# A change to a kernel

A Trainium2 kernel in Tile. Each change is traced through the code before it is run; then its result is given, and at the end why.

## The inputs

From the reference program:

~~~python
D_MODEL = 1024
BATCH = 1
SEQ = 1024
DEPTH = 1
PLE_DIM = 256
CONV_HEADS = 8
CONV_HEAD_DIM = 64
CONV_WIDTH = CONV_HEADS * CONV_HEAD_DIM
CONV_K = 3
MLA_HEADS = 8
Q_LORA = 256
KV_LORA = 128
QK_NOPE = 64
QK_ROPE = 32
V_HEAD = 64
MLA_WIDTH = MLA_HEADS * V_HEAD
D_MIX = CONV_WIDTH + MLA_WIDTH
D_IN = 3 * CONV_WIDTH + Q_LORA + KV_LORA + QK_ROPE
D_FF = 2816
FFN_CONV_K = 3
Q_BLOCK = 128
ROPE_THETA = 10000.0
EPS = 1e-6
kernel_name = "hybrid_shortconv_mla_convffn_ple"
_first_inputs = setup_inputs
_narrow_inputs = setup_inputs
~~~

The reference program's inputs, by name, type and shape:

~~~text
x: float32 [1, 1024, 1024]
p: float32 [1, 1, 1024, 256]
norm_mix_g: float32 [1, 1024]
w_in: float32 [1, 1024, 1952]
conv_w: float32 [1, 3, 512]
q_norm_g: float32 [1, 256]
w_uq: float32 [1, 256, 768]
kv_norm_g: float32 [1, 128]
w_ukv: float32 [1, 128, 1024]
w_o: float32 [1, 1024, 1024]
norm_ffn_g: float32 [1, 1024]
w_up: float32 [1, 1024, 5632]
ffn_conv_w: float32 [1, 3, 5632]
ffn_conv_b: float32 [1, 5632]
w_down: float32 [1, 2816, 1024]
ple_norm_g: float32 [1, 1024]
w_ple_gate: float32 [1, 1024, 1024]
w_ple_proj: float32 [1, 256, 1024]
final_norm_g: float32 [1024]
~~~

## The kernel

This version passes the check below. Parts that the changes do not touch are left out, as marked.

~~~python
from contextlib import ExitStack
import concourse.bass as bass
import concourse.tile as tile
from concourse import mybir
from concourse._compat import with_exitstack
F32 = mybir.dt.float32
FR = mybir.dt.float32r
I32 = mybir.dt.int32
AF = mybir.ActivationFunctionType
ALU = mybir.AluOpType
AX = mybir.AxisListType
P = 128
S = 1024
D = 1024
H = 8
NC_ = D // P
NFF = 22
EPS = 1e-6
SCALE = 96.0 ** -0.5
GROUPS = [3, 3, 3, 3, 3, 3, 4]
POOLW = 256
# ... lines 22 to 30 stand in the diff
    tt = nc.vector.tensor_tensor
    ptt = nc.gpsimd.tensor_tensor
    stt = nc.vector.scalar_tensor_tensor
    ctx.enter_context(tc.manual_schedule(engines={mybir.EngineType.PE}))
    def pool(name, side, bufs=1):
        st = ExitStack()
        p = st.enter_context(tc.tile_pool(name=name, bufs=bufs, side=side, reuse_waits="tile"))
        return p, st.close
    const, const_done = pool("const", "left")
    wp, wp_done = pool("wp", "left", 2)
    tmp, tmp_done = pool("tmp", "left", 4)
    pst = ExitStack()
    ps = pst.enter_context(tc.tile_pool(name="ps", bufs=2, space=bass.MemoryType.PSUM, reuse_waits="tile"))
    ps_done = pst.close
    dram = ctx.enter_context(tc.tile_pool(name="dram", bufs=1, space=bass.MemoryType.DRAM))
    f = lambda t: t.bitcast(F32)
    HALF = [slice(0, 512), slice(512, 1024)]
    tpool = [tmp]
    def ft(dt=F32, shape=None):
        return tpool[0].tile(shape or [P, S], dt, name="tmp")
    def big():
        return ps.tile([P, S], F32, name="big")
    smallf = [lambda: ps.tile([P, 512], F32, name="small", bufs=4)]
    def small():
        return smallf[0]()
    def halves(p):
        return [p[:, s] for s in HALF]
    def pieces(acc):
        if isinstance(acc, list):
            return [(acc[i], HALF[i]) for i in range(2)]
        return [(acc, slice(0, S))]
    clock = [0.0]
    later = []
    def defer(us, fn):
        later.append((clock[0] + us, len(later), fn))
    def tick(us):
        clock[0] += us
        while True:
            due = [x for x in later if x[0] <= clock[0]]
            if not due:
                return
            x = min(due)
            later.remove(x)
            x[2]()
    def flush():
        while later:
            x = min(later)
            later.remove(x)
# ... lines 79 to 84 stand in the diff
    onesr = const.tile([P, P], FR, name="onesr")
    nc.vector.memset(f(onesr), 1.0)
    eps = const.tile([P, 1], F32, name="eps")
    nc.vector.memset(eps, EPS)
    warm = const.tile([P, 1], F32, name="warm")
    act(out=warm, in_=eps, func=AF.Copy)
    def vc(i):
        return vec[:, i:i + 1]
    def load_raw(src, n=1024, eng=None):
        raw = wp.tile([P, n], F32, name="wraw", bufs=3)
        (eng or nc.sync).dma_start(out=raw, in_=src)
        return raw
    loeng = [nc.gpsimd]
    def load_unit(src, n=1024, to=None):
        raw = load_raw(src, n)
        wh, wl = to or (wp.tile([P, n], FR, name="whi"), wp.tile([P, n], FR, name="wlo"))
        act(out=wh, in_=raw, func=AF.Copy)
        loeng[0].tensor_tensor(out=wl, in0=raw, in1=f(wh), op=ALU.subtract)
        return wh, wl
    tiny = []
    def gemm(acc, wh, wl, xh, xl, first, last, sl=HALF, more=False):
        hv = acc if isinstance(acc, list) else halves(acc)
        for w, x, a, z in ((wh, xh, first, False), (wh, xl, False, False), (wl, xh, False, last)):
            for p, s in zip(hv, sl):
                mm(p, w, x[:, s], start=a, stop=z, skip_group_check=more)
                for fn in tiny[0:2]:
                    fn()
                del tiny[0:2]
        tick(0.00127 * sum(x.stop - x.start for x in sl))
    def blocks(acc, w, base, xh, xl, ks, n):
        for k in ks:
            c = slice((base + k) * P, (base + k) * P + P)
            gemm(acc, w[0][:, c], w[1][:, c], xh[k], xl[k], k == 0, k == n - 1)
    def unit_gemm(u, xh, xl, acc=None):
        w = load_unit(wun[u])
# ... lines 120 to 122 left out
    def rsqrt(y, v, t):
# ... lines 124 to 126 left out
        ts(out=yi, in0=yi, scalar1=-1.0, scalar2=float(0x5F3759DF), op0=ALU.mult, op1=ALU.add)
        for _ in range(3):
            act(out=t, in_=y, func=AF.Square)
            stt(out=t, in0=t, scalar=-0.5, in1=v, op0=ALU.mult, op1=ALU.mult)
            stt(out=y, in0=t, scalar=1.5, in1=y, op0=ALU.add, op1=ALU.mult)
    def rbc(ss, dim, r, wait, then, gap=0.5, sh=None, sl=None):
        n = ss.shape[1]
        sh = sh or ft(FR)[:, 0:n]
        sl = sl or ft(FR)[:, 0:n]
        nc.vector.tensor_copy(out=sh, in_=ss)
        tt(out=sl, in0=ss, in1=f(sh), op=ALU.subtract)
        q = ft()[:, 0:n]
        parts = [slice(c, min(c + 512, n)) for c in range(0, n, 512)]
        def part(i):
# ... lines 141 to 144 left out
            act(out=ss[:, s], in_=p, func=AF.Identity, scale=1.0 / dim, bias=eps)
# ... lines 146 to 148 left out
            else:
                then(r)
        defer(wait, lambda: part(0))
    def keep(n):
        p = small()
        for _ in range(n):
            mm(p, onesr, hh[0][:, 0:512], start=True, stop=True)
    def rbc_last(sums, dim, then):
        n = sums[0].shape[1] // P
        p8 = small()
        for t in range(n):
            for i, ss in enumerate(sums):
                mm(p8[:, t:t + 1], ss[:, t * P:t * P + P], ones, start=i == 0, stop=i == len(sums) - 1)
        v, y, t = [const.tile([P, n], F32, name=m) for m in ("rv", "ry", "rt")]
        nc.vector.tensor_scalar(out=v, in0=p8[:, 0:n], scalar1=1.0 / dim, scalar2=EPS, op0=ALU.mult, op1=ALU.add)
        act(out=t, in_=v, func=AF.Sqrt)
        nc.vector.reciprocal(out=y, in_=t)
        stt(out=t, in0=y, scalar=-0.5, in1=y, op0=ALU.mult, op1=ALU.mult)
        tt(out=t, in0=t, in1=v, op=ALU.mult)
        stt(out=y, in0=t, scalar=1.5, in1=y, op0=ALU.add, op1=ALU.mult)
        keep(5)
        p = small()[:, 0:n * P]
        for t in range(n):
            mm(p[:, t * P:t * P + P], y[:, t:t + 1].to_broadcast([P, P]), ident, start=True, stop=True)
        then(p)
    def norm(sh, sl, dim):
# ... lines 175 to 178 left out
        def first():
            p8.append(small())
            for t in range(n):
                for i, z in enumerate((sh, sl)):
                    tiny.append(lambda t=t, i=i, z=z: mm(p8[0][:, 2 * t:2 * t + 2], z[t // 4][:, t % 4 * P:t % 4 * P + P], onesr[:, 0:2], start=i == 0, stop=i == 1))
        def root():
            while tiny:
                tiny.pop(0)()
            v, y, t = [const.tile([P, 8], F32, name=m, bufs=2)[:, 0:n] for m in ("nv", "ny", "nt")]
            yh, yl = [const.tile([P, 8], FR, name=m, bufs=2)[:, 0:n] for m in ("nyh", "nyl")]
            ts(out=v, in0=p8[0][:, 0:2 * n:2], scalar1=1.0 / dim, scalar2=EPS, op0=ALU.mult, op1=ALU.add)
            yi = y.bitcast(I32)
            ts(out=yi, in0=v.bitcast(I32), scalar1=1, scalar2=None, op0=ALU.logical_shift_right)
            ts(out=yi, in0=yi, scalar1=-1.0, scalar2=float(0x5F3759DF), op0=ALU.mult, op1=ALU.add)
            for _ in range(3):
                vt(out=t, in0=y, in1=y, op=ALU.mult)
                stt(out=t, in0=t, scalar=-0.5, in1=v, op0=ALU.mult, op1=ALU.mult)
                stt(out=y, in0=t, scalar=1.5, in1=y, op0=ALU.add, op1=ALU.mult)
            nc.vector.tensor_copy(out=yh, in_=y)
            vt(out=yl, in0=y, in1=f(yh), op=ALU.subtract)
            ys.extend((yh, yl))
        rs = []
        def second():
            for t in range(n):
                if t % 4 == 0:
                    rs.append(small()[:, 0:min(4, n - t) * P])
                c = t % 4 * P
                for i, y in enumerate(ys):
                    tiny.append(lambda p=rs[-1][:, c:c + P], y=y[:, t:t + 1], i=i: mm(p, y.to_broadcast([P, P]), identr, start=i == 0, stop=i == 1))
        return first, root, second, rs
    def conv3(src, w, bias):
        t = ft()
        if bias is None:
            act(out=t, in_=src, func=AF.Copy, scale=vc(w + 1))
        else:
            act(out=t, in_=src, func=AF.Identity, scale=vc(w + 1), bias=vc(bias))
        stt(out=t[:, 1:S], in0=src[:, 0:S - 1], scalar=vc(w), in1=t[:, 1:S], op0=ALU.mult, op1=ALU.add)
        stt(out=t[:, 0:S - 1], in0=src[:, 1:S], scalar=vc(w + 2), in1=t[:, 0:S - 1], op0=ALU.mult, op1=ALU.add)
        return t
    def split(src, hi, lo, eng=None):
        nc.scalar.copy(out=hi, in_=src)
        (eng or nc.gpsimd).tensor_tensor(out=lo, in0=src, in1=f(hi), op=ALU.subtract)
    def split_gain(x, g, hi, lo):
        act(out=hi, in_=x, func=AF.Copy, scale=g)
        stt(out=lo, in0=x, scalar=g, in1=f(hi), op0=ALU.mult, op1=ALU.subtract)
    def square_acc(ss, x, first, eng=None):
        if first:
            act(out=ss, in_=x, func=AF.Square)
        else:
            q = ft()[:, 0:x.shape[1]]
            act(out=q, in_=x, func=AF.Square)
            (eng or nc.gpsimd).tensor_tensor(out=ss, in0=ss, in1=q, op=ALU.add)
    def times(out_, acc, b):
        for p, s in pieces(acc):
            tt(out=out_[:, s], in0=p, in1=b[:, s], op=ALU.mult)
    latp, lat_done = pool("latp", "left")
    hp, h_done = pool("hp", "right")
    rawp, raw_done = pool("rawp", "right")
    qh = [latp.tile([P, S], FR, name=f"qh{i}") for i in range(2)]
    ql = [latp.tile([P, S], FR, name=f"ql{i}") for i in range(2)]
    kvh = latp.tile([P, S], FR, name="kvh")
    kvl = latp.tile([P, S], FR, name="kvl")
    T = latp.tile([P, S], F32, name="ropet")
    kth = [latp.tile([P, S], FR, name=f"kth{i}") for i in range(3)]
    ktl = [latp.tile([P, S], FR, name=f"ktl{i}") for i in range(3)]
    hh = [hp.tile([P, S], FR, name=f"hh{c}") for c in range(NC_)]
    hl = [hp.tile([P, S], FR, name=f"hl{c}") for c in range(NC_)]
# ... lines 246 to 250 left out
    for _ in range(8):
        mm(pkr[1], onesr, hl[7][:, 0:512], start=True, stop=True)
    for c in range(NC_):
        raw = load_raw(wlat[c], 448)
        x = ft()
        if c == 0:
            for s in HALF:
                nc.sync.dma_start(out=x[:, s], in_=xT[c][:, s])
        else:
            nc.sync.dma_start(out=x, in_=xT[c])
        if c == 1:
            nc.sync.dma_start(out=ident, in_=cst[:, S:S + P])
        wh = wp.tile([P, 512], FR, name="whi")
        wl = wp.tile([P, 384], FR, name="wlo")
        nc.vector.tensor_copy(out=wh[:, 0:384], in_=raw[:, 0:384])
        nc.vector.tensor_copy(out=wh[:, 448:512], in_=raw[:, 384:448])
        if c == 0:
            for s in HALF:
                nc.vector.tensor_scalar(out=hh[c][:, s], in0=x[:, s], scalar1=vc(V_MIX), scalar2=None, op0=ALU.mult)
            for s in HALF:
                stt(out=hl[c][:, s], in0=x[:, s], scalar=vc(V_MIX), in1=f(hh[c])[:, s], op0=ALU.mult, op1=ALU.subtract)
        else:
            split_gain(x, vc(V_MIX + c), hh[c], hl[c])
        tt(out=wl, in0=raw[:, 0:384], in1=f(wh)[:, 0:384], op=ALU.subtract)
        tt(out=wh[:, 384:448], in0=raw[:, 384:448], in1=f(wh)[:, 448:512], op=ALU.subtract)
# ... lines 276 to 280 left out
        for h in range(2):
            mm(pkr[h], wh[:, 384:512], hh[c][:, HALF[h]], start=a, stop=False)
        for h in range(2):
            mm(pkr[h], wh[:, 384:512], hl[c][:, HALF[h]], start=False, stop=z)
        tick(0.87)
    nc.sync.dma_start(out=T, in_=cst[:, 0:S])
# ... lines 287 to 290 left out
    nc.scalar.copy(out=rawq[1], in_=pq[1])
    krt = ft()
    for h in range(2):
        s = HALF[h]
        nc.scalar.copy(out=rawkv[:, s], in_=pkv[h])
        nc.scalar.copy(out=krt[64:128, s], in_=pkr[h][0:64])
        tt(out=rawkr[64:128, s], in0=pkr[h][64:128], in1=krt[64:128, s], op=ALU.add)
    def lat_norm(rows, dim, g, his, los):
        for i, t in enumerate(rows):
            square_acc(ss, t, i == 0)
        def then(r):
            for i, t in enumerate(rows):
                stt(out=t, in0=t, scalar=vc(g + i), in1=r, op0=ALU.mult, op1=ALU.mult)
                split(t, his[i], los[i])
        r = rawp.tile([P, S], F32, name="rbc")
        defer(14.0, lambda: rbc(ss, dim, r, 10.0, then, sh=kth[1], sl=kth[2]))
    r1 = [None]
    def lat_q():
        for t in rawq:
            ptt(out=t, in0=t, in1=r1[0], op=ALU.mult)
        lat_norm(rawq, 256, V_Q, qh, ql)
    def lat_kv():
        ptt(out=rawkv, in0=rawkv, in1=r1[0], op=ALU.mult)
        lat_norm([rawkv], 128, V_KV, [kvh], [kvl])
    def k_split(b, r, c, src):
        act(out=kth[b][r, c], in_=src, func=AF.Copy, scale=SCALE)
        stt(out=ktl[b][r, c], in0=src, scalar=SCALE, in1=f(kth[b])[r, c], op0=ALU.mult, op1=ALU.subtract)
    def lat_kr():
        tt(out=rawkr[64:128], in0=rawkr[64:128], in1=r1[0][64:128], op=ALU.mult)
        tt(out=rawkr[64:128], in0=rawkr[64:128], in1=T[64:128], op=ALU.mult)
        sw = ft()
        nc.scalar.copy(out=sw[64:96], in_=rawkr[96:128])
        nc.scalar.copy(out=sw[96:128], in_=rawkr[64:96])
        tt(out=sw[64:128], in0=sw[64:128], in1=rawkr[64:128], op=ALU.add)
        k_split(0, slice(64, 128), slice(0, S), sw[64:128])
# ... lines 326 to 331 left out
        defer(42, lat_kv)
        defer(80, lat_kr)
    rbc(ss, D, hp.tile([P, S], F32, name="rbc"), 6.0, set_r1)
    ycp, yc_done = pool("ycp", "left")
    yh, yl = [], []
    for b in range(4):
        pc = unit_gemm(U_CONV + 3 * b, hh, hl)
        t0 = ft()
        times(t0, pc, r1[0])
        pg = unit_gemm(U_CONV + 3 * b + 1, hh, hl)
        ptt(out=t0, in0=t0, in1=r1[0], op=ALU.mult)
        tt(out=t0, in0=pg, in1=t0, op=ALU.mult)
# ... lines 344 to 350 stand in the diff
        yh.append(a)
        yl.append(z)
    flush()
    raw_done()
    h_done()
    yp, y_done = pool("yp", "right")
    atp, at_done = pool("atp", "right")
    YH = [yp.tile([P, S], FR, name=f"ymh{i}") for i in range(4)]
    YL = [yp.tile([P, S], FR, name=f"yml{i}") for i in range(4)]
    V = [atp.tile([P, H, P], FR, name=f"v{k}") for k in range(8)]
    kwh = atp.tile([P, 512], FR, name="kwh")
    kwl = atp.tile([P, 512], FR, name="kwl")
    raw = load_raw(wukv)
    vwh = atp.tile([P, 512], FR, name="vwh")
    vwl = atp.tile([P, 512], FR, name="vwl")
    nc.scalar.copy(out=vwh, in_=raw[:, 512:1024])
    ptt(out=vwl, in0=raw[:, 512:1024], in1=f(vwh), op=ALU.subtract)
    nc.scalar.copy(out=kwh, in_=raw[:, 0:512])
    ptt(out=kwl, in0=raw[:, 0:512], in1=f(kwh), op=ALU.subtract)
    def v_chunk(k):
        c = slice(k * P, k * P + P)
# ... lines 372 to 376 left out
        nc.scalar.copy(out=V[k][:, :, 0:64], in_=p3)
        tt(out=V[k][:, :, 64:128], in0=p3, in1=f(V[k])[:, :, 0:64], op=ALU.subtract)
        tick(0.65)
    def k_pair(h, n):
        p = small()
        c = slice(h * 64, h * 64 + P)
        gemm([p], kwh[:, c], kwl[:, c], kvh, kvl, True, True, [HALF[n]])
        for i in range(2):
            k_split((h + i) % 3, slice(0, 64), HALF[n], p[i * 64:i * 64 + 64])
    uq = [None]
    def q_head(h, n):
        if h % 2 == 0 and n == 0:
            uq[0] = load_unit(wuq[h // 2], 512)
        if n == 0:
            qT[h] = [atp.tile([P, S], FR, name=m, bufs=2) for m in ("qth", "qtl")]
        p = small()
        s = HALF[n]
        wh, wl = uq[0]
        for k in range(2):
            c = slice(k * 256 + (h % 2) * P, k * 256 + (h % 2) * P + P)
            gemm([p], wh[:, c], wl[:, c], qh[k], ql[k], k == 0, k == 1, [s])
        q = ft()[:, 0:512]
        tt(out=q, in0=p, in1=T[:, s], op=ALU.mult)
        split(q, qT[h][0][:, s], qT[h][1][:, s])
    qT = {}
    x1d = dram.tile([NC_, P, S], F32, name="x1d")
    oc = {}
    ow = {}
    def out_conv(d, ks):
        if d % 2 == 0 and ks[0] == 0:
            ow[d // 2] = load_unit(wun[U_OC + d // 2])
# ... lines 408 to 410 left out
        if ks[-1] == 3:
            x = ft()
            nc.sync.dma_start(out=x, in_=xT[d])
            for p, s in pieces(oc[d]):
                tt(out=x[:, s], in0=p, in1=x[:, s], op=ALU.add)
            nc.sync.dma_start(out=x1d[d], in_=x)
    NT = 8 * H
    E_ = {}
    PT = {}
    def scores(i):
        h = i // 8
        c = slice(i % 8 * P, i % 8 * P + P)
# ... lines 423 to 425 left out
        for s in HALF:
            mm(p[:, s], qa[:, c], ka[:, s], start=True, stop=False)
        for s in HALF:
            mm(p[:, s], qa[:, c], kz[:, s], start=False, stop=False)
        for s in HALF:
            mm(p[:, s], qz[:, c], ka[:, s], start=False, stop=True)
        m = const.tile([P, 1], F32, name="mx", bufs=4)
        su = const.tile([P, 1], F32, name="sm", bufs=4)
        nc.vector.tensor_reduce(m, p, AX.X, ALU.max, negate=True)
        e = ft()
# ... lines 436 to 438 left out
        if i % 8 in ACTN:
            act(out=e[:, 0:w], in_=e[:, 0:w], func=AF.Copy, scale=su)
        else:
            nc.vector.tensor_scalar(out=e[:, 0:w], in0=e[:, 0:w], scalar1=su, scalar2=None, op0=ALU.mult)
        if POOLW:
            nc.gpsimd.tensor_scalar(out=e[:, w:S], in0=e[:, w:S], scalar1=su, scalar2=None, op0=ALU.mult)
        E_[i] = e
        tick(1.3)
    def transposes(i):
        if i % 2 == 0:
            PT[i // 2] = (ptp.tile([P, 8, 256], FR, name="pth"), ptp.tile([P, 8, 256], FR, name="ptl"))
        pth, ptl = PT[i // 2]
        e = E_.pop(i)
        qs = slice(i % 2 * P, i % 2 * P + P)
        for g in range(2):
            t = small().rearrange("p (k q) -> p k q", q=P)
            for k in range(4):
                nc.tensor.transpose(t[:, k, :], e[:, (g * 4 + k) * P:(g * 4 + k) * P + P], ident)
            ks = slice(g * 4, g * 4 + 4)
# ... lines 458 to 464 stand in the diff
        for k in range(8):
            if k < 7:
                mm(o, V[k][:, h, :], pth[:, k, :], start=k == 0, stop=False)
            mm(o[0:64], V[k][:, h, 0:64], ptl[:, k, :], start=False, stop=False)
# ... lines 469 to 475 stand in the diff
        ptt(out=YL[h // 2][b, c], in0=y[b], in1=f(YH[h // 2])[b, c], op=ALU.subtract)
        tick(1.75)
    out_conv(0, [0, 1, 2])
    out_conv(1, [0, 1, 2])
    for k in range(2):
        v_chunk(k)
        out_conv(k, [3])
    for d in range(2, NC_):
        if d == 7:
            scores(0)
        out_conv(d, [0, 1, 2, 3])
        if d == 7:
            scores(1)
        v_chunk(d)
        if d in (3, 4):
            k_pair(0, d - 3)
        if d in (4, 5):
# ... lines 493 to 500 stand in the diff
        if i % 2 == 0 and i >= 2:
            values(i // 2 - 1)
        if i % 8 in (0, 1) and h % 2 == 1 and h < H - 1:
# ... lines 504 to 509 stand in the diff
    xt, xt_done = pool("xt", "left", 18)
# ... lines 511 to 516 stand in the diff
    late = [bt(F32) for c in range(4)]
    x1 += [[bt(F32), late[c]] for c in range(4)]
    for d in range(NC_):
        for x, s in zip(x1[d], HALF):
            nc.sync.dma_start(out=x, in_=x1d[d][:, s])
    x2d = dram.tile([NC_, P, S], F32, name="x2d")
    accs = {}
    ws = {}
    def out_mla(d, ks):
        if d % 2 == 0 and ks[0] == 0:
            ws[d // 2] = load_unit(wun[U_OM + d // 2])
        if d not in accs:
            accs[d] = [small(), small()] if d in (2, 7) else big()
        blocks(accs[d], ws[d // 2], d % 2 * 4, YH, YL, ks, 4)
# ... lines 531 to 541 stand in the diff
            q = ss if d == 0 else ft()
            for p, x, s in zip(accs[d] if isinstance(accs[d], list) else halves(accs[d]), x1[d], HALF):
                tt(out=x, in0=p, in1=x, op=ALU.add)
                act(out=q[:, s], in_=x, func=AF.Square)
# ... lines 546 to 585 stand in the diff
             5: ("s1", "t1"), 6: ("s2", "t2"), 7: ("s3", "t3")}
    BANK = {1: 0, 2: 0, 6: 1, 7: 1, 4: 1, 5: 2, 3: 2}
    FIRST = (1, 6, 5)
    class Unit:
        def __init__(self, a, bs, read):
            self.a, self.bs, self.read, self.banks = a, bs, read, {}
        def step(self, i, read=True):
            m = BANK[i]
            if i in FIRST:
                self.banks[m] = bank()
            p = self.banks[m]
            wh, wl = self.a[TERMS[i][0]]
            n = len(self.bs)
            for k, b in enumerate(self.bs):
                c = slice(k * P, k * P + P)
                xh, xl = b[TERMS[i][1]]
                gemm([p], wh[:, c], wl[:, c], xh, xl, i in FIRST and k == 0, k == n - 1, FULL, i not in FIRST)
            if read:
                self.got(i)
        def got(self, i):
            self.read(i, self.banks[BANK[i]])
    held = [None]
    def run(unit):
        for i in (1, 6, 5, 2, 7, 3):
            unit.step(i)
            if i == 1 and held[0]:
                held[0].step(4)
        held[0] = unit
# ... lines 614 to 669 stand in the diff
        acc = [bank(), bank()]
        w, base = (wj[0], d * 256) if d < 4 else (wj[d // 2 - 1], d % 2 * 256)
        for k in range(2):
            c = slice(base + k * P, base + k * P + P)
            gemm(acc, w[0][:, c], w[1][:, c], ph[k][0], ph[k][1], k == 0, k == 1)
            if k == 0 and between:
                between()
        t = ft()
        for p, s in pieces(acc):
# ... lines 679 to 706 stand in the diff
            else:
                post.append(fn)
        def gate():
            tpool[0] = tmpb
            t = conv3(ag, V_FW + 6 * c, V_FB + 2 * c)
            act(out=t, in_=t, func=AF.Silu)
            out_.append(t)
        def up():
            tpool[0] = tmpb
            t = conv3(au, V_FW + 6 * c + 3, V_FB + 2 * c + 1)
            tt(out=t, in0=out_[0], in1=t, op=ALU.mult)
            nc.sync.dma_start(out=gud[c], in_=t)
        return Unit(a, bs, read)
    post = [], []
    u0 = up_unit(0, None, post[0])
    weights = []
    dve_order.enter_context(tc.manual_schedule(engines={mybir.EngineType.DVE}))
    sq, sh = ft(), halves(ft(FR))
    for p, x, s in zip(accs[7], x1[7], HALF):
# ... lines 726 to 731 stand in the diff
        tt(out=z, in0=ss[:, s], in1=f(h), op=ALU.subtract)
    ps_done()
    pb = ctx.enter_context(tc.tile_pool(name="pb", bufs=8, space=bass.MemoryType.PSUM, reuse_waits="tile"))
    def bank():
# ... lines 736 to 811 stand in the diff
        run(up_unit(c))
    run_last()
    tmpb_done()
# ... lines 815 to 820 stand in the diff
    x1 = [xp.tile([P, S], F32, name=f"x{c}") for c in range(NC_)]
    gp, g_done = pool("gp", "right", 12)
    gt = lambda: gp.tile([P, S], FR, name="gu")
    hh, hl, wg = [], [], []
    def gate_unit():
        d = len(wg)
        wg.append(load_unit(wun[U_GATE + d], to=(gt(), gt()) if d < 6 else None))
    col = 0
    c0 = 0
    for g, n in enumerate(GROUPS):
        last = g == len(GROUPS) - 1
        gu = []
        for k in range(n):
            y = ft()
            nc.sync.dma_start(out=y, in_=gud[c0 + k])
            gu.append((gt(), gt()))
# ... lines 837 to 843 stand in the diff
                w = load_unit(wdn[:, col:col + 2 * n * P], 2 * n * P)
                col += 2 * n * P
            if d == 0:
                p01 = [[bank(), bank()] for _ in range(2)]
                for i in range(2):
                    blocks(p01[i], w, i * n, gh, gl, range(2), n)
            p = p01[d] if d < 2 else [bank(), bank()]
            blocks(p, w, d % 2 * n, gh, gl, range(2 if d < 2 else 0, n), n)
            for q, s in pieces(p):
                tt(out=x1[d][:, s], in0=q, in1=x1[d][:, s], op=ALU.add)
            if last:
                hh.append(xp.tile([P, S], FR, name=f"hh{d}"))
                hl.append(xp.tile([P, S], FR, name=f"hl{d}"))
                split_gain(x1[d], vc(V_PLE + d), hh[d], hl[d])
                if d in (1, 3, 5):
                    gate_unit()
        c0 += n
# ... lines 861 to 867 left out
    def gate_evac(i, d, pg, pj):
        a, b = PARTS[i]
        s = slice(a, b)
        gz = ft()
        g, z = gz[:, 0:b - a], gz[:, 512:512 + b - a]
        tt(out=g, in0=pg, in1=r3[0][:, s], op=ALU.mult)
# ... lines 874 to 876 left out
        tt(out=z, in0=pj, in1=g, op=ALU.mult)
        tt(out=x1[d][:, s], in0=x1[d][:, s], in1=z, op=ALU.add)
        if b == S and d >= 6:
            tt(out=z, in0=x1[d][:, s], in1=x1[d][:, s], op=ALU.mult)
            last_sq.append(z)
        elif d == 0:
            act(out=sf[i], in_=x1[d][:, s], func=AF.Square)
        else:
            act(out=g, in_=x1[d][:, s], func=AF.Square)
            tt(out=sf[i], in0=sf[i], in1=g, op=ALU.add)
        if b == S and d in (0, 1, 4):
            act(out=x1[d][:, s], in_=x1[d][:, s], func=AF.Copy, scale=vc(V_FIN + d))
    def set_r3(r):
        r3[0] = r
        while gate_pend:
            gate_evac(*gate_pend.pop(0))
    def final(i):
        a, b = PARTS[i]
        def put(d, o, r):
            stt(out=o, in0=x1[d][:, a:b], scalar=vc(V_FIN + d), in1=r, op0=ALU.mult, op1=ALU.mult)
        def put_late(d, r):
            o = x1[d][:, a:b]
            put(d, o, r)
            nc.sync.dma_start(out=out[d][:, a:b], in_=o)
        def run(r):
# ... lines 902 to 905 left out
            rs = tl.tile([P, b - a], F32, name="rf")
            nc.scalar.copy(out=rs, in_=r)
            for i, (d0, d1) in enumerate(((2, 3), (0, 5), (1, 6), (4, 7))):
                o = ft(F32, [P, 2, b - a])
                for j, d in enumerate((d0, d1)):
                    if d in (0, 1, 4):
                        ptt(out=o[:, j], in0=x1[d][:, a:b], in1=rs, op=ALU.mult)
                    else:
                        put(d, o[:, j], r)
# ... lines 915 to 918 left out
    for d in range(NC_):
        square_acc(ss, x1[d], d == 0, nc.vector)
    rbc(ss, D, xp.tile([P, S], F32, name="rbc"), 16.0, set_r3)
    for i, (a, b) in enumerate(PARTS):
        s = slice(a, b)
        ps2 = []
        for d in range(NC_):
# ... lines 926 to 928 left out
            pj = tl.tile([P, 512], F32, name="pj", bufs=4)[:, 0:b - a]
            nc.sync.dma_start(out=pj, in_=pjd[d][:, s])
            def gate(pg, w, ks):
                for k in ks:
                    c = slice(k * P, k * P + P)
                    gemm([pg], w[0][:, c], w[1][:, c], hh[k], hl[k], k == 0, k == NC_ - 1, [s])
            if i == d == 0:
                for j in range(2):
                    ps2.append(bank())
                    gate(ps2[j], wg[j], range(7))
            if i == 0 and d < 2:
                pg = ps2[d]
                gate(pg, w, [7])
            else:
                pg = bank()[:, 0:b - a]
                gate(pg, w, range(8))
            if r3[0] is None:
                gate_pend.append((i, d, pg, pj))
# ... lines 947 to 975 left out
def kernel(**inputs):
# ... lines 977 to 981 left out
    def chunks(w):
        return w.reshape(-1, P, w.shape[1])
    def unit(w):
        return np.ascontiguousarray(chunks(w).transpose(1, 0, 2)).reshape(P, -1)
    def units_dk(w, per):
        k, n = w.shape[0] // P, w.shape[1] // P
        t = w.reshape(k, P, n // per, per, P).transpose(2, 1, 3, 0, 4)
        return [t[i].reshape(P, -1) for i in range(n // per)]
    w_in, w_o, w_up, w_dn = a["w_in"][0], a["w_o"][0], a["w_up"][0], a["w_down"][0]
    us = []
    for b in range(4):
        for o in (0, 1024, 512):
# ... lines 994 to 1002 stand in the diff
        dn += units_dk(w_dn[c0 * P:(c0 + n) * P], 2)
        c0 += n
    for d in range(NC_):
        us.append(unit(a["w_ple_gate"][0][:, d * P:d * P + P]))
    us += units_dk(a["w_ple_proj"][0], 4)
    def swap(w):
        return cat([w[..., 16:32], w[..., 0:16]], -1)
    kr = w_in[:, 1920:1952]
    wlat = cat([w_in[:, 1536:1952], swap(kr)], 1).reshape(NC_, P, 448)
    uq = a["w_uq"][0].reshape(2, P, H, 96)
    uq = cat([uq, swap(uq[..., 64:96])], -1)
    uq = uq.reshape(2, P, 4, 256).transpose(2, 1, 0, 3).reshape(4, P, 512)
    ukv = a["w_ukv"][0].reshape(P, H, 2, 64).transpose(0, 2, 1, 3).reshape(P, 1024)
    def col(v):
        return v.reshape(-1, P).T
    def convw(w):
        n = w.shape[1] // P
        return w.reshape(3, n, P).transpose(2, 1, 0)
    fw = convw(a["ffn_conv_w"][0]).reshape(P, 2, NFF, 3).transpose(0, 2, 1, 3).reshape(P, -1)
    fb = col(a["ffn_conv_b"][0]).reshape(P, 2, NFF).transpose(0, 2, 1).reshape(P, -1)
    vecs = cat([col(a["norm_mix_g"][0]), col(a["norm_ffn_g"][0]), col(a["ple_norm_g"][0]),
                col(a["final_norm_g"]), col(a["q_norm_g"][0]), col(a["kv_norm_g"][0]),
                convw(a["conv_w"][0]).reshape(P, -1), fw, fb], 1)
    arrs = {
        "xT": a["x"][0].T.reshape(NC_, P, S),
# ... lines 1028 to 1033 stand in the diff
        "vecs": vecs,
        "cst": _constants(),
    }
    nc = bacc.Bacc("TRN2", target_bir_lowering=False, num_devices=1, dynamic_dma_scratch_size=1024)
    arrays, args = {}, []
    for k, v in arrs.items():
        v = np.ascontiguousarray(v)
        assert v.dtype == np.float32
        arrays[f"in_{k}_dram"] = v
        args.append(nc.dram_tensor(f"in_{k}_dram", v.shape, F32, kind="ExternalInput").ap())
    args.append(nc.dram_tensor("out_0_dram", (NC_, P, S), F32, kind="ExternalOutput").ap())
    with tile.TileContext(nc, schedule_with_timeline_sim=True) as tc:
        tile_block(tc, *args)
    r = run_bass_kernel_spmd(nc, [arrays], core_ids=[0])
    o = r.results[0]["out_0_dram"]
    return np.ascontiguousarray(o.reshape(D, S).T).reshape(1, S, D)
~~~

## The check

Each version is built for the chip and then run in the instruction-level simulator with its race detector on. The run must end, and the outputs must be finite and agree with the reference within bounds. A version can fail by a data race, a semaphore race, a deadlock, NaN or inf, wrong values, a read of memory that it has not written, or a refusal by the build. The simulator fills memory that was never written with NaN and refuses most reads of bytes that still belong to an earlier tile. Tile gives a tile its slot at its first write; tiles of one tag take their slots in the order in which the code first writes them, while other ready work may be reordered; a deadlock over slots is found when the kernel is built.

## Change 1, to the kernel above

~~~diff
--- before.py
+++ after.py
@@ -22,9 +22,10 @@
 ACTN = (0, 3, 6)
 V_MIX, V_FFN, V_PLE, V_FIN, V_Q, V_KV, V_CW, V_FW, V_FB = 0, 8, 16, 24, 32, 34, 35, 47, 179
 NV = 223
-U_CONV, U_OC, U_OM, U_UP, U_GATE, U_PROJ = 0, 12, 16, 20, 64, 72
+U_CONV, U_OC, U_OM, U_GATE, U_PROJ = 0, 12, 16, 20, 28
+A11, A12, A21, A22 = range(4)
 @with_exitstack
-def tile_block(ctx, tc, xT, pT, wlat, wun, wdn, wuq, wukv, vecs, cst, out):
+def tile_block(ctx, tc, xT, pT, wlat, wun, wup, wdn, wuq, wukv, vecs, cst, out):
     nc = tc.nc
     mm = nc.tensor.matmul
     act = nc.scalar.activation
@@ -79,6 +80,8 @@
             x[2]()
     vec = const.tile([P, NV], F32, name="vec")
     nc.scalar.dma_start(out=vec, in_=vecs)
+    neg = vec[:, V_FW:V_FB].rearrange("p (c j) -> p c j", j=6)[:, :, 3:6]
+    nc.vector.tensor_scalar(out=neg, in0=neg, scalar1=-1.0, scalar2=None, op0=ALU.mult)
     ident = const.tile([P, P], F32, name="ident")
     ones = const.tile([P, 1], F32, name="ones")
     nc.vector.memset(ones, 1.0)
@@ -344,7 +347,9 @@
         t1 = conv3(t0, V_CW + 3 * b, None)
         ptt(out=t1, in0=t1, in1=r1[0], op=ALU.mult)
         pb = unit_gemm(U_CONV + 3 * b + 2, hh, hl)
-        tt(out=t1, in0=pb, in1=t1, op=ALU.mult)
+        bc = ft()
+        nc.scalar.copy(out=bc, in_=pb)
+        tt(out=t1, in0=bc, in1=t1, op=ALU.mult)
         a = ycp.tile([P, S], FR, name=f"ych{b}")
         z = ycp.tile([P, S], FR, name=f"ycl{b}")
         split(t1, a, z)
@@ -458,7 +463,7 @@
             nc.scalar.copy(out=pth[:, ks, qs], in_=t)
             tt(out=ptl[:, ks, qs], in0=t, in1=f(pth)[:, ks, qs], op=ALU.subtract)
         tick(0.87)
-    def values(j):
+    def values(j, yt=None):
         h = j // 4
         pth, ptl = PT.pop(j)
         o = small()[:, 0:256]
@@ -469,7 +474,7 @@
         mm(o, V[7][:, h, :], pth[:, 7, :], start=False, stop=True)
         b = slice(h % 2 * 64, h % 2 * 64 + 64)
         c = slice(j % 4 * 256, j % 4 * 256 + 256)
-        y = yp.tile([P, 256], F32, name="yt", bufs=3)
+        y = yt or atp.tile([P, 256], F32, name="yt", bufs=3)
         nc.scalar.copy(out=y[b], in_=o[64:128])
         tt(out=y[b], in0=o[0:64], in1=y[b], op=ALU.add)
         nc.gpsimd.tensor_copy(out=YH[h // 2][b, c], in_=y[b])
@@ -493,8 +498,28 @@
             q_head(0, d - 4)
     yc_done()
     ptp, pt_done = pool("ptp", "left", 2)
+    wsum = [{m: dram.tile([2, P, 512], F32, name=f"w{m}_{b}") for m in ("s1", "s2", "s3", "s4")} for b in range(NFF // 2)]
+    dmas = []
+    for b0, b1 in ((0, 6), (6, 11)):
+        for m, src in (("s1", A21), ("s2", A11), ("s3", A11), ("s4", A12), ("s1", A22), ("s3", A21), ("s2", "s1"), ("s4", "s2")):
+            for b in range(b0, b1):
+                dmas.append((wsum[b], m, src, b))
+    def add_blocks(n):
+        for _ in range(min(n, len(dmas))):
+            w, m, src, b = dmas.pop(0)
+            o = w[m].rearrange("c p n -> p c n")
+            i = (w[src] if isinstance(src, str) else wup[2 * b:2 * b + 2, src]).rearrange("c p n -> p c n")
+            if m in seen[b]:
+                nc.gpsimd.dma_start(out=o, in_=i, accum_op=ALU.add)
+            else:
+                nc.sync.dma_start(out=o, in_=i)
+            seen[b].add(m)
+    seen = [set() for _ in wsum]
+    dma_order = ExitStack()
+    dma_order.enter_context(tc.manual_schedule(engines={mybir.EngineType.Pool, mybir.EngineType.SP}))
     for i in range(NT):
         h = i // 8
+        add_blocks(2)
         if i + 2 < NT:
             scores(i + 2)
         transposes(i)
@@ -504,6 +529,7 @@
             k_pair(h + 1, i % 8)
         if i % 8 in (2, 4) and h < H - 1:
             q_head(h + 1, i % 8 // 2 - 1)
+    dma_order.close()
     at_done()
     pt_done()
     lat_done()
@@ -511,6 +537,11 @@
     sp, s_done = pool("sp", "left")
     tmpb, tmpb_done = pool("tmpb", "left", 4)
     rr = sp.tile([P, S], F32, name="rr")
+    bxp, bx_done = pool("bx", "right")
+    b1 = lambda: bxp.tile([P, 512], FR, name="b1", bufs=24)
+    identr = b1()[:, 0:P]
+    nc.scalar.copy(out=identr, in_=ident)
+    wjt = [(b1(), b1()) for _ in range(2)]
     bt = lambda dt=FR: xt.tile([P, 512], dt, name="xt")
     sl = [bt() for _ in range(2)]
     x1 = [[bt(F32), bt(F32)] for c in range(4)]
@@ -531,11 +562,48 @@
     loeng[0] = nc.vector
     out_mla(0, [0, 1, 2])
     out_mla(1, [0, 1, 2])
-    values(NT // 2 - 1)
+    values(NT // 2 - 1, ft()[:, 0:256])
     out_mla(2, [0, 1, 2])
     ss = ft()
     ph, wj = [], []
     dve_order = ExitStack()
+    low = [None]
+    bs = [{} for _ in range(4)]
+    y1, y2 = x1[0:4], x1[4:8]
+    def behind(fn):
+        if low[0]:
+            low[0]()
+        low[0] = fn
+    def diff(o, p, q):
+        tt(out=o, in0=p, in1=q, op=ALU.subtract)
+    def put(src, h, z, sign=1.0):
+        if sign > 0:
+            nc.scalar.copy(out=h, in_=src)
+            behind(lambda: diff(z, src, f(h)))
+        else:
+            act(out=h, in_=src, func=AF.Copy, scale=sign)
+            behind(lambda: stt(out=z, in0=src, scalar=sign, in1=f(h), op0=ALU.mult, op1=ALU.subtract))
+        return h, z
+    def gain(c):
+        for x in x1[c]:
+            act(out=x, in_=x, func=AF.Copy, scale=vc(V_FFN + c))
+    def put_1(k):
+        bs[k]["b11"] = put(y1[k][0], b1(), b1())
+        diff(y1[k][0], y1[k][1], y1[k][0])
+        bs[k]["t1"] = put(y1[k][0], b1(), b1())
+    def put_3(k):
+        diff(y1[k][1], y1[k][1], y2[k][1])
+        bs[k]["t3"] = put(y1[k][1], b1(), b1())
+    def put_b21(k):
+        bs[k]["b21"] = put(y2[k][0], b2s[k][0][:, T1S], b2s[k][1][:, T1S])
+    def put_b22(k):
+        bs[k]["b22"] = put(y2[k][1], b2s[k][0][:, T2S], b2s[k][1][:, T2S], -1.0)
+    def put_t2(k):
+        diff(y2[k][1], y2[k][1], y1[k][0])
+        bs[k]["t2"] = put(y2[k][1], bt(), bt())
+    def put_t4(k):
+        diff(y2[k][0], y2[k][0], y2[k][1])
+        bs[k]["t4"] = put(y2[k][0], bt(), bt())
     for d in range(NC_):
         out_mla(d, [3] if d < 3 else [0, 1, 2, 3])
         if d < 7:
@@ -546,40 +614,38 @@
                 nc.sync.dma_start(out=x2d[d][:, s], in_=x)
             if d:
                 tt(out=ss, in0=ss, in1=q, op=ALU.add)
+            gain(d)
+        if d in (4, 5, 6):
+            put_1(d - 4)
+            put_3(d - 4)
+            behind(None)
         if d in (3, 4):
             raw = load_raw(pT[d - 3])
             ph.append((tmpb.tile([P, S], FR, name="tmp"), tmpb.tile([P, S], FR, name="tmp")))
             split(raw, *ph[-1], nc.vector)
         if d == 5:
             wj.append(load_unit(wun[U_PROJ]))
-    y_done()
+    b2s = [[yp.tile([P, S], FR, name=f"y{m}{k}") for m in ("mh", "ml")] for k in range(4)]
     T1S, T2S = HALF
-    def stationary(g, u, n, mid, mk, later):
-        lo, hi = slice(0, n), slice(n, 2 * n)
+    def stationary(g, u, s14, s23, later):
         a = {}
+        w2 = lambda m: wp.tile([P, S], FR, name=m)
+        mid = lambda n: sp.tile([P, n * 512], FR, name=f"wm{n}", bufs=6 if n == 2 else 4)
         def put(names, src, h, z, eng):
             nc.scalar.copy(out=h, in_=src)
             eng.tensor_tensor(out=z, in0=src, in1=f(h), op=ALU.subtract)
             for i, m in enumerate(names):
-                c = slice(i * n, i * n + n)
+                c = slice(i * 512, i * 512 + 512)
                 a[m] = (h[:, c], z[:, c])
-        w2 = lambda m: wp.tile([P, 2 * n], FR, name=m)
-        put(["a11", "a12"], g, w2("whi"), w2("wlo"), nc.vector)
-        s14, s23 = mk("s14"), mk("s23")
-        def sums():
-            tt(out=s14[:, lo], in0=u[:, lo], in1=u[:, hi], op=ALU.add)
-            tt(out=s23[:, lo], in0=s14[:, lo], in1=g[:, lo], op=ALU.subtract)
-            tt(out=s14[:, hi], in0=g[:, hi], in1=s23[:, lo], op=ALU.subtract)
-            tt(out=s23[:, hi], in0=g[:, lo], in1=u[:, lo], op=ALU.subtract)
-            put(["s1", "s4"], s14, mid(2), mid(2), nc.vector)
-        def rest():
-            put(["s2", "s3"], s23, mid(2), mid(2), nc.vector)
-            put(["a22"], u[:, hi], mid(1), mid(1), nc.gpsimd)
+        steps = [lambda: put(["a11", "a12"], g, w2("whi"), w2("wlo"), nc.vector),
+                 lambda: put(["s1", "s4"], s14, mid(2), mid(2), nc.vector),
+                 lambda: put(["s2", "s3"], s23, mid(2), mid(2), nc.vector),
+                 lambda: put(["a22"], u, mid(1), mid(1), nc.gpsimd)]
         if later is None:
-            sums()
-            rest()
+            for fn in steps:
+                fn()
         else:
-            later.extend((sums, rest))
+            later.extend(steps)
         return a
     FULL = [slice(0, 512)]
     TERMS = {1: ("a11", "b11"), 2: ("a12", "b21"), 3: ("s4", "b22"), 4: ("a22", "t4"),
@@ -614,56 +680,8 @@
     def run_last():
         held[0].step(4)
         held[0] = None
-    bxp, bx_done = pool("bx", "right")
     pjd = dram.tile([NC_, P, S], F32, name="pjd")
     gud = dram.tile([NFF, P, S], F32, name="gud")
-    b1 = lambda: bxp.tile([P, 512], FR, name="b1", bufs=24)
-    b2 = lambda: bxp.tile([P, S], FR, name="b2", bufs=8)
-    identr = b1()[:, 0:P]
-    nc.scalar.copy(out=identr, in_=ident)
-    wjt = [(b1(), b1()) for _ in range(2)]
-    low = [None]
-    bs = [{} for _ in range(4)]
-    def behind(fn):
-        if low[0]:
-            low[0]()
-        low[0] = fn
-    def raw_moving(name, c0, tiles):
-        for k in range(4):
-            x, g = x1[c0 + k][0], vc(V_FFN + c0 + k)
-            h, z = tiles(k)
-            act(out=h, in_=x, func=AF.Copy, scale=g)
-            behind(lambda x=x, g=g, h=h, z=z: stt(out=z, in0=x, scalar=g, in1=f(h), op0=ALU.mult, op1=ALU.subtract))
-            bs[k][name] = (h, z)
-        behind(None)
-    def diff(o, p, q):
-        tt(out=o, in0=p, in1=q, op=ALU.subtract)
-    def scaled(c, i, r=None):
-        o = x1[c][i]
-        stt(out=o, in0=o, scalar=vc(V_FFN + c), in1=rr[:, HALF[i]] if r is None else r, op0=ALU.mult, op1=ALU.mult)
-    def put(src, h, z):
-        nc.scalar.copy(out=h, in_=src)
-        behind(lambda: diff(z, src, f(h)))
-        return h, z
-    y1, y2 = x1[0:4], x1[4:8]
-    def put_t1(k, rs=(None, None)):
-        for i in range(2):
-            scaled(k, i, rs[i])
-        diff(y1[k][0], y1[k][1], y1[k][0])
-        bs[k]["t1"] = put(y1[k][0], b1(), b1())
-    def put_b22(k):
-        scaled(k + 4, 1)
-        bs[k]["b22"] = put(y2[k][1], b2s[k][0][:, T2S], b2s[k][1][:, T2S])
-    def put_t3(k):
-        diff(y1[k][1], y2[k][1], y1[k][1])
-        diff(y2[k][1], y2[k][1], y1[k][0])
-        bs[k]["t3"] = put(y1[k][1], b1(), b1())
-    def put_t2(k):
-        bs[k]["t2"] = put(y2[k][1], bt(), bt())
-    def put_t4(k):
-        scaled(k + 4, 0)
-        diff(y2[k][0], y2[k][0], y2[k][1])
-        bs[k]["t4"] = put(y2[k][0], bt(), bt())
     def embed_weights(j):
         wj.append(load_unit(wun[U_PROJ + 1][:, j * 512:j * 512 + 512], 512, wjt[j]))
     def embed(d, between=None):
@@ -679,28 +697,36 @@
             nc.scalar.copy(out=t[:, s], in_=p)
         nc.scalar.dma_start(out=pjd[d], in_=t)
     def up_unit(c, later=None, post=None):
-        raws = [load_raw(wun[U_UP + 2 * c + j]) for j in range(2)]
-        mid = lambda n: sp.tile([P, n * 512], FR, name=f"wm{n}", bufs=6 if n == 2 else 4)
-        a = stationary(raws[0], raws[1], 512, mid, lambda m: sp.tile([P, S], F32, name=m), later)
+        def load(to, src):
+            nc.sync.dma_start(out=to, in_=src)
+        g, u = load_raw(wup[c, 0:2].rearrange("q p n -> p q n")), wp.tile([P, S], F32, name="wraw", bufs=3)[:, 0:512]
+        load(u, wup[c, A22])
+        s14, s23 = [sp.tile([P, S], F32, name=m) for m in ("s14", "s23")]
+        for to, m in ((s14[:, T1S], "s1"), (s14[:, T2S], "s4"), (s23[:, T1S], "s2"), (s23[:, T2S], "s3")):
+            load(to, wsum[c // 2][m][c % 2])
+        a = stationary(g, u, s14, s23, later)
         ag, au = tmp.tile([P, S], F32, name="tmp"), tmp.tile([P, S], F32, name="tmp")
-        add = lambda o, p, q: tt(out=o, in0=p, in1=q, op=ALU.add)
         out_, half = [], []
         def read(i, p):
             g1, g2, u1, u2 = ag[:, T1S], ag[:, T2S], au[:, T1S], au[:, T2S]
-            if i in (1, 2):
-                tt(out=u1 if i == 1 else g1, in0=p, in1=rr[:, T1S], op=ALU.mult)
+            if i == 1:
+                nc.scalar.copy(out=u1, in_=p)
+            elif i == 2:
+                tt(out=g1, in0=p, in1=rr[:, T1S], op=ALU.mult)
             elif i == 5:
-                add(u2, p, u1)
+                diff(u2, u1, p)
             elif i == 7:
-                add(u2, p, u2)
+                diff(u2, u2, p)
             elif i in (3, 6):
-                add(g2, p, g2 if half else u1)
+                diff(g2, g2 if half else u1, p)
                 half.append(i)
+                if len(half) == 2:
+                    tt(out=g2, in0=g2, in1=rr[:, T2S], op=ALU.mult)
+                    finish(gate)
             else:
-                add(u1, p, u1)
+                diff(u1, u1, p)
+                tt(out=au, in0=au, in1=rr, op=ALU.mult)
                 finish(up)
-            if i in (3, 6) and len(half) == 2:
-                finish(gate)
         def finish(fn):
             if post is None:
                 fn()
@@ -726,6 +752,9 @@
         tt(out=x, in0=p, in1=x, op=ALU.add)
         act(out=sq[:, s], in_=x, func=AF.Square)
         nc.sync.dma_start(out=x2d[7][:, s], in_=x)
+    gain(7)
+    for k in range(2):
+        put_b21(k)
     for h, z, s in zip(sh, sl, HALF):
         tt(out=ss[:, s], in0=ss[:, s], in1=sq[:, s], op=ALU.add)
         nc.vector.tensor_copy(out=h, in_=ss[:, s])
@@ -736,76 +765,58 @@
         return pb.tile([P, 512], F32, name="bk")
     smallf[0] = bank
     norm_first, norm_root, norm_second, rs = norm(sh, sl, D)
-    b2s = [(b2(), b2()) for _ in range(4)]
-    raw_moving("b11", 0, lambda k: (b1(), b1()))
     embed(0)
+    for j in range(2):
+        embed_weights(j)
+    put_1(3)
     embed(1, norm_first)
     norm_root()
-    for j in range(2):
-        embed_weights(j)
-    raw_moving("b21", 4, lambda k: [z[:, T1S] for z in b2s[k]])
+    put_b21(2)
+    put_b21(3)
+    for k in range(4):
+        put_b22(k)
     embed(2)
     norm_second()
     embed(3)
     for i in range(2):
         nc.scalar.copy(out=rr[:, HALF[i]], in_=rs[i])
+    u1 = up_unit(1, weights, post[1])
+    put_3(3)
+    behind(None)
+    weights.pop(0)()
+    weights.pop(0)()
+    for k in range(4):
+        put_t2(k)
+    for k in range(4):
+        put_t4(k)
+    behind(None)
     for d in range(4, NC_):
         embed(d)
-    u1 = up_unit(1, weights, post[1])
-    u0.step(1, False)
-    put_t1(0, rs)
-    put_t1(1, rs)
-    put_t1(2)
-    put_t1(3)
+    for i in (1, 5):
+        for unit in (u0, u1):
+            unit.step(i)
     weights.pop(0)()
-    put_b22(0)
-    behind(None)
-    u0.got(1)
-    u0.step(2)
-    put_b22(1)
-    put_b22(2)
-    u1.step(1)
-    put_b22(3)
-    behind(None)
-    u1.step(2)
-    u0.step(5, False)
-    put_t3(0)
-    put_t3(1)
-    u0.got(5)
-    u1.step(5, False)
-    put_t3(2)
-    put_t3(3)
-    u1.got(5)
-    u0.step(3, False)
-    for k in range(4):
-        put_t2(k)
-    behind(None)
-    u0.got(3)
     weights.pop(0)()
-    u1.step(3, False)
-    put_t4(0)
-    u1.got(3)
-    u0.step(6, False)
-    put_t4(1)
-    u0.got(6)
-    put_t4(2)
-    u1.step(6, False)
-    put_t4(3)
-    behind(None)
+    for unit in (u0, u1):
+        unit.step(2)
     u2 = up_unit(2, weights)
-    u1.got(6)
+    weights.pop(0)()
+    for i in (3, 6):
+        for unit in (u0, u1):
+            unit.step(i)
+    weights.pop(0)()
     u0.step(7)
-    weights.pop(0)()
     u1.step(7)
     post[0].pop(0)()
     u0.step(4)
+    weights.pop(0)()
     weights.pop(0)()
     post[1].pop(0)()
     u1.step(4)
     dve_order.close()
     post[0].pop(0)()
     post[1].pop(0)()
-    for i in (1, 2, 5, 6, 7, 3):
+    for i in (1, 6, 5, 2, 7, 3):
         u2.step(i)
     held[0] = u2
     for c in range(3, NFF):
@@ -815,6 +826,7 @@
     s_done()
     xt_done()
     bx_done()
+    y_done()
     tpool[0] = tmp
     loeng[0] = nc.vector
     xp, x_done = pool("xp", "left")
@@ -837,7 +849,7 @@
             split(y, *gu[-1], nc.vector)
         if g == 0:
             for d in range(NC_):
-                nc.sync.dma_start(out=x1[d], in_=x2d[d])
+                nc.gpsimd.dma_start(out=x1[d], in_=x2d[d])
         gh, gl = [x[0] for x in gu], [x[1] for x in gu]
         for d in range(NC_):
             if d % 2 == 0:
@@ -994,9 +1006,7 @@
             us.append(unit(w_in[:, o + b * P:o + b * P + P]))
     us += units_dk(w_o[0:512], 2)
     us += units_dk(w_o[512:1024], 2)
-    for c in range(NFF):
-        for o in (0, NFF * P):
-            us.append(unit(w_up[:, o + c * P:o + c * P + P]))
+    wup = w_up.reshape(2, 4, P, 2, NFF, P).transpose(4, 3, 0, 2, 1, 5).reshape(NFF, 4, P, 512)
     dn = []
     c0 = 0
     for n in GROUPS:
@@ -1028,6 +1038,7 @@
         "pT": a["p"][0, 0].T.reshape(2, P, S),
         "wlat": wlat,
         "wun": np.stack(us),
+        "wup": wup,
         "wdn": cat(dn, 1),
         "wuq": uq,
         "wukv": ukv,
~~~

### Trace

1. Hunks in the diff's order.
 - Constants: `U_UP` goes; `A11..A22` and the input `wup` are added.
 - `neg` scales three of every six FFN conv taps in `vec` by -1.
 - Conv block: `pb` is copied to SBUF tile `bc` before the multiply.
 - `values`: optional `yt`; tag "yt" moves from `yp` to `atp`.
 - `wsum` DRAM tiles, `add_blocks(2)` per attention trip, manual order on Pool and SP.
 - `bxp` opens before the MLA output; `identr` and `wjt` come earlier.
 - `values(NT // 2 - 1, ft()[:, 0:256])`; new or rewritten helpers `put`, `gain`, `put_1`, `put_3`, `put_b21`, `put_b22`, `put_t2`, `put_t4`.
 - Loop over d: `gain(d)`, `put_1(d - 4)`, `put_3(d - 4)`, `behind(None)`.
 - `b2s` moves into `yp`'s tags; `stationary` takes ready sums.
 - `up_unit` loads from `wup` and `wsum`; `read` changes signs; the start-up order changes.
 - `y_done()` moves down; `x2d` reloads go through gpsimd; host packing of `wup`.

2. Packing. `reshape(2, 4, P, 2, NFF, P).transpose(4, 3, 0, 2, 1, 5)` gives [c, gate/up, k-half, p, k, n]. So index 0 is gate/first half, 1 gate/second, 2 up/first, 3 up/second, which matches `A11, A12, A21, A22`. Each is [128, 512], four k-blocks of 128. `wh[:, c]` for k = 0..3 picks those blocks.

3. The DRAM sums. There are 8 terms x 11 pairs = 88 DMAs at two per trip, so they end at trip 43 of 64. Order for one b: s1=A21, s2=A11, s3=A11, s4=A12, s1+=A22, s3+=A21, s2+=s1, s4+=s2. Result: s1=A21+A22, s3=A11+A21, s2=A11+A21+A22, s4=A12+s2. An accumulate reads its destination and writes later, so each needs the earlier DMA's semaphore. The Trainium skill's DMA page says the same queue does not order them. The DRAM tiles are Tile tiles, so each access through `w[m]` carries RAW and WAW dependencies with semaphores. Accumulation is issued from gpsimd, the engine that page requires for it.

4. Signs. With the up rows negated, S1=-s1, S2=-s2, S3=s3, S4=s4, and `a22` holds -A22. Moving operands intended: b22=-B22, t1=T1, t3=B12-B22=-T3, t2=B22-T1=T2, t4=B21-T2=-T4. Banks: bank 0 gives P1, then P1+P2. Bank 1 gives -P6, then -P6-P7, then that plus P4. Bank 2 gives -P5, then -P5-P3. `read`: g1=(P1+P2)*rr. u2 = u1-(-P5) and then minus bank 1, so P1+P5+P6+P7. g2 = P1+P6+P5+P3. u1 = P1+P6+P7-P4. All four agree with the Winograd form, and `neg` undoes the negated up rows. The algebra closes, given the operands as intended.

5. Are early `b1` tiles legal over `atp`'s old space? `identr` is written in code before `values(NT // 2 - 1, ...)` reads V. If slots overlap, the copy waits for V's release, which depends on every accessor. The PE instructions before that `values` call are `out_mla(0..1, ...)`, which read YH, YL and `wp` tiles, and none needs a b1 tile. ACT is not manually ordered here, so `values`' scalar copy can pass the waiting `identr` copy. No cycle appears in the printed lines.

6. `b2s` uses names `ymh{k}`, `yml{k}`, the tags of YH and YL with one slot each. It is created after the d loop, whose last `out_mla(7, ...)` is the last reader of YH and YL. First writes by `put_b21` wait on that release. In space, the 32 KiB of the old `b2` tiles is replaced by these slots.

7. The `put` and `behind` protocol. `put` issues `nc.scalar.copy(out=h, in_=src)` and then `behind(lambda: diff(z, src, f(h)))`. `behind(fn)` runs the previously held closure and stores the new one. So the low part of a tile is emitted only at the next `behind` call. Question: is `src` ever rewritten between a `put` and the next `behind`?

8. `put_1(k)`, run for k = 0 at d = 4:
 - `put(y1[0][0], b1(), b1())`: h11 = round(B11); the closure L = (z11 = y1[0][0] - h11) is stored, not emitted.
 - `diff(y1[k][0], y1[k][1], y1[k][0])`: emitted now; y1[0][0] becomes B12 - B11 = T1.
 - `put(y1[0][0], ...)` for t1: scalar copy of T1, then `behind` runs L, so z11 = y1[0][0] - h11, read after the overwrite.
 Hence z11 = T1 - round(B11), not B11 - round(B11). Does anything flush between the first two lines? No `behind(None)` stands there; the only flush in the loop follows `put_3(d - 4)`. Tile orders accesses by the order in which they are issued, so the diff's overwrite precedes L's read on every schedule.

9. Middle and last trips: k = 1, 2 at d = 5, 6 start with `low[0]` empty and behave the same. k = 3 comes later, after `embed_weights`; its first `put` flushes b21(1) and holds b11(3), then the same overwrite follows. All four `b11` low tiles are wrong.

10. Effect. `gemm` adds wh·xh, wh·xl and wl·xh, so the b11 sum is close to A11·(h11 + T1 - h11) = A11·T1 in place of A11·B11. P1 enters g1, g2, u1 and u2 in every up unit, c = 0..21. The error is of order one, and finite: every tile involved was written.

11. The other uses of `put`. `put_3`: the t1 closure reads y1[k][0], unchanged by its diff on y1[k][1]. `put_t2`: b22(3)'s closure is flushed inside `put_3(3)`'s `put`, and `behind(None)` follows. `put_t4(0)`: t2(3) is pending on y2[3][1], which the diff on y2[0][0] leaves alone. These close; only `put_1` overwrites its pending source.

12. `load_raw(wup[c, 0:2].rearrange("q p n -> p q n"))` feeds a [128, 1024] tile from a [128, 2, 512] view. Element counts match; whether the builder accepts the differing ranks is not shown, so no refusal is claimed.

13. Weighing. The `put_1` overwrite is certain on every schedule and yields finite wrong FFN results. No build fault, race or cycle was established before it. The forecast is wrong values, met at the output comparison.

Verdict before the run: it gives wrong values (chance of passing: 4 in 100).

### Result

The version deadlocked.

~~~text
DeadlockException: Deadlock detected!
Tile s14_5557 (needed by I-5559, InstDMACopy from kernel.py::701) is waiting for a slot of tag 's14' (without tag= or offset=, a tile's tag is its name) of pool 'sp' (bufs=1); all of that tag's slots are held by s14_5329.
Tile s23_5558 (needed by I-5561, InstDMACopy from kernel.py::701) is waiting for a slot of tag 's23' (without tag= or offset=, a tile's tag is its name) of pool 'sp' (bufs=1); all of that tag's slots are held by s23_5330.
Tile whi_5343 (needed by I-5345, InstTensorCopy from kernel.py::635) is waiting for a slot of tag 'whi' (without tag= or offset=, a tile's tag is its name) of pool 'wp' (bufs=2); all of that tag's slots are held by whi_5020, whi_5125.
Tile b1_5199 (needed by I-5201, InstTensorCopy from kernel.py::581) is waiting for a slot of tag 'b1' (without tag= or offset=, a tile's tag is its name) of pool 'bx' (bufs=24); all of that tag's slots are held by b1_4687, b1_4689, b1_4690, b1_4691, b1_4692, b1_4949, b1_4950, b1_4953, b1_4954, b1_4958, b1_4959, b1_5004, b1_5005, b1_5008, b1_5009, b1_5013, b1_5014, b1_5065, b1_5066, b1_5069, b1_5070, b1_5074, b1_5075, b1_5194.
Tile wraw_5801 (needed by I-5802, InstDMACopy from kernel.py::98) is waiting for a slot of tag 'wraw' (without tag= or offset=, a tile's tag is its name) of pool 'wp' (bufs=3); all of that tag's slots are held by wraw_5325, wraw_5553, wraw_5555.
Tile wm1_5678 (needed by I-5680, InstTensorCopy from kernel.py::635) is waiting for a slot of tag 'wm1' (without tag= or offset=, a tile's tag is its name) of pool 'sp' (bufs=4); all of that tag's slots are held by wm1_5137, wm1_5138, wm1_5523, wm1_5524.
If the tiles on a line above must be live at the same time, raise bufs= for their tag or give some of them another tag.
  line 1056, in kernel: with tile.TileContext(nc, schedule_with_timeline_sim=True) as tc:
~~~

## Trying a fix

b1_5199 finds 24 `b1` slots held: `identr`, four `wjt`, eighteen from `put_1` and `put_3` for k = 0 to 2, and b1_5194, the high part of `b11` in `put_1(3)`. The following low parts also need slots and stand on DVE, in manual order, before `norm_root`. `identr` is freed only by `norm_second`'s matmuls in `embed(3)`, `wjt` by `embed(5)` and `embed(7)`; those wait for `norm_root`. Moving `put_1(3)` before it set this off. The s14, s23, whi, wraw and wm1 lines follow from it. The 24 lasting tiles fit once these five leave, so the repair orders the remaining writes behind `norm_root` and the embeds. More buffers would cost 10 KiB. The overwrite of step 8 needs a flush as well.

~~~diff
--- before.py
+++ after.py
@@ -590,4 +590,5 @@
     def put_1(k):
         bs[k]["b11"] = put(y1[k][0], b1(), b1())
+        behind(None)
         diff(y1[k][0], y1[k][1], y1[k][0])
         bs[k]["t1"] = put(y1[k][0], b1(), b1())
@@ -769,5 +770,4 @@
     for j in range(2):
         embed_weights(j)
-    put_1(3)
     embed(1, norm_first)
     norm_root()
@@ -782,4 +782,7 @@
         nc.scalar.copy(out=rr[:, HALF[i]], in_=rs[i])
     u1 = up_unit(1, weights, post[1])
+    for d in range(4, NC_):
+        embed(d)
+    put_1(3)
     put_3(3)
     behind(None)
@@ -791,6 +794,4 @@
         put_t4(k)
     behind(None)
-    for d in range(4, NC_):
-        embed(d)
     for i in (1, 5):
         for unit in (u0, u1):
~~~

Before `norm_root` only 23 `b1` slots are taken. The last six writes then need five releases, all from PE work that waits on no later DVE instruction. `behind(None)` emits B11's low part before its source becomes T1. No tile is added. Remaining risks are the `wm2` slots, where the third weight step of `u1` must wait for `u0.step(3)`, left-out lines, and the untested DRAM sums. The recount of `wm2`, `xt` and `bk` finds no cycle, so a pass is more likely than not. Chance of passing: 72 in 100.

The patched version passed the check.

The pass confirms that the slot cycle is gone and that the values agree with the flush in `put_1`; no run tested either hunk alone, and the patched version was not run on a chip. The patch cures both faults and keeps PE's order. In the code it gives up preparing k = 3 between the embeds. Its b11 pair needs only the release of `identr`, so by the count of `b1` slots it could stand directly behind `norm_root`; no run tried that. One sentence of the try says too much: of the low parts of `put_1(3)`, only that of b11 stands on DVE before `norm_root`. The closure of t1's low part is first emitted by `put_b21(2)`, after `norm_root`. The blocked b11 low part is enough for the cycle.

## Why change 1 failed

The rule, from the message: a tile waits while all slots of its tag are held, and the build deadlocks when the releases themselves wait for the blocked write. The kernel before the change also first-writes 29 `b1` tiles, but there every `embed` precedes `put_t1`, so five slots came back in time. The second fault's rule: a deferred closure reads its source when it is emitted, so it must be flushed before an overwrite.

On a chip. The build stops while the instructions are being ordered, so no program exists and nothing reaches a chip.

The trace in hindsight. No step counted the slots of `b1`. Step 5 asked only whether its space overlapped `atp`'s, so its "No cycle appears in the printed lines" was false for the version as a whole, and step 9 visited `put_1(3)` for values alone. Step 13's "No build fault, race or cycle was established" rested on no count of that tag. `bufs=24`, the `b1()` calls and their order were all printed.

Steps 7 to 10 hold by the code. The build stopped before any value was computed, so the overwrite never showed in a run; the patched version flushes first with `behind(None)`. What was wrong was ranking it first.

To carry over. When a change moves first writes of a fixed-`bufs` tag earlier, recount the live tiles at each write and check that whatever frees the missing slots does not depend on the blocked write, whether through data, through another slot or through the order of a manually ordered engine. An unchanged total does not settle it.
